# A change to a kernel

A Trainium2 kernel in raw Bass. Each change is traced through the code before it is run; then its result is given, and at the end why.

## The inputs

From the reference program:

~~~python
D_MODEL = 1024
BATCH = 1
SEQ = 256
DEPTH = 1
CHUNK = 64
POOL_GROUPS = 4
POOL_WINDOWS = (2, 4, 8, 16)
POOL_WIDTH = D_MODEL // 2
POOL_GROUP_DIM = POOL_WIDTH // POOL_GROUPS
SB_HEAD_DIM = 64
SB_HEADS = D_MODEL // 128
SB_WIDTH = SB_HEADS * SB_HEAD_DIM
SB_BLOCK = 128
MEM_LEN = 256
X_HEADS = 4
X_HEAD_DIM = D_MODEL // 16
X_WIDTH = X_HEADS * X_HEAD_DIM
N_BRANCHES = 3
D_FF = -(-8 * D_MODEL // (3 * 256)) * 256
RMS_EPS = 1e-6
IN_WIDTH = POOL_WIDTH + 3 * SB_WIDTH + X_WIDTH + N_BRANCHES * D_MODEL
HEAD_DIM = 64
MOBA_HEADS = 8
MOBA_BLOCK = 256
MOBA_TOPK = 3
DSA_HEADS = 8
DSA_MAX_TOPK = 256
IDX_HEADS = 8
IDX_DIM = 64
N_GROUPS = 4
EXPERTS_PER_GROUP = 8
N_EXPERTS = N_GROUPS * EXPERTS_PER_GROUP
EXPERT_TOPK = 2
EXPERT_FF = 512
DISPATCH_BLOCK = 256
Q_CHUNK = 128
ROPE_THETA = 10000.0
NEG = -1e30
MOBA_WIDTH = MOBA_HEADS * HEAD_DIM
DSA_WIDTH = DSA_HEADS * HEAD_DIM
IDX_SCALE = (IDX_HEADS * IDX_DIM) ** -0.5
IN_COLS = sum(IN_SIZES)
def setup_inputs(seed=0):
    out = dict(first_inputs(seed))
    for name, value in second_inputs(seed + 1).items():
        if name != "x":
            out[name + "_2"] = value
    return out
def setup_inputs(seed=0):
    import zlib
    import numpy as np
    out = dict(_drawn_inputs(seed))
    spreads = {}
    factors = {'pool_scale': 2.792,
     'norm_mem': 6.942,
     'norm_ffn_post': 3.063,
     'g_mix_2': 4.26,
     'g_ffn_2': 4.033,
     'b_group_2': 8.0,
     'b_expert_2': 16.01,
     'g_final_2': 8.093}
    for name, (base, spread) in spreads.items():
        noise = np.random.default_rng([zlib.crc32(name.encode()), seed]).standard_normal(out[name].shape)
        drawn = base * np.exp(spread * noise) if base else spread * noise
        out[name] = __import__('jax').numpy.asarray(drawn.astype(out[name].dtype))
    for name, factor in factors.items():
        out[name] = (out[name] * factor).astype(out[name].dtype)
    return out
~~~

## The kernel

This version passes the check below. Parts that the changes do not touch are left out, as marked.

~~~python
import numpy as np
import concourse.bass as bass
from concourse import mybir
F32 = mybir.dt.float32
F32R = mybir.dt.float32r
I32 = mybir.dt.int32
ACT = mybir.ActivationFunctionType
ALU = mybir.AluOpType
AX = mybir.AxisListType
P = 128
T = 256
TB = T // P
D = 1024
KC = D // P
DH = 64
# ... lines 16 to 19 left out
UC = 256
# ... lines 21 to 28 left out
SLOTS = 32
CHOICE_WARM = 10
QUAD = 4
# ... lines 32 to 80 left out
    def add(name, w, c0, kc=KC, cols=UC, k0=0, **more):
        src = w[k0 * P:(k0 + kc) * P, c0:c0 + cols].rearrange("(c p) n -> p c n", p=P)
# ... lines 83 to 106 left out
        src = down[i * UC:(i + 1) * UC, :].rearrange("(c p) n -> p c n", p=P)
# ... lines 108 to 115 left out
    src = w2.rearrange("(c p) n -> p c n", p=P)
# ... lines 117 to 139 left out
    first = {}
# ... lines 141 to 238 left out
def layers_kernel(nc, a, table, windows, out):
# ... lines 240 to 243 left out
    NF = FF // UC
# ... lines 245 to 251 left out
    SLOT_B = 4 * UNIT
    arena_at = at
    arena = put("arena", [P, 12, UNIT], F32)
    ring = arena[:, 1:4, :]
    split_at = at
    w_split = put("w_split", [P, 3, 2, UNIT], F32R)
    w_hi, w_lo = w_split[:, :, 0, :], w_split[:, :, 1, :]
# ... lines 259 to 261 left out
    x_hi, x_lo = x_both[:, :, 0, :], x_both[:, :, 1, :]
# ... lines 263 to 268 left out
    gain_rows = [put(f"gain_row{i}", [P, D], F32) for i in range(2)]
# ... lines 270 to 274 left out
    vec = put("vec", [P, 44], F32)
    ones_r = put("ones", [P, P], F32R)
    ones = ones_r[:, :].bitcast(F32)
    stat = put("stat", [P, 8, 8], F32)
    sq_part = put("sq_part", [P, TB, 4], F32)
# ... lines 280 to 290 left out
    ident = const("ident")
    temp_at = arena_at + 4 * SLOT_B
    temp_end = arena_at + 12 * SLOT_B
    where = temp_at
    def temp(name, shape, dt=F32, at_=None):
        nonlocal where
        if at_ is None:
            at_ = where
            where += 4 * int(np.prod(shape[1:]))
            assert where <= temp_end, name
        return nc.alloc_sbuf_tensor_at(name, shape, dt, offset=at_)
# ... lines 302 to 313 left out
    mk = temp("mk", [P, 2, T])
    mv = temp("mv", [P, TB, T])
    gates_at = where
    gates = temp("gates", [P, 24, T])
    win = temp("win", [P, 4, CAUSAL], at_=arena_at)
    pool_w_sb = temp("pool_w_sb", [P, 4, P])
    mixed = temp("mixed", [P, 4, T], at_=gates_at + 16384 + 1024)
    x_f = temp("x_f", [P, KC, T], at_=gates_at)
# ... lines 322 to 327 stand in the diff
    silu_g = temp("silu_g", [P, 2 * T], at_=heads_end)
    act_f = temp("act_f", [P, 2 * T], at_=heads_end + 2048)
    low_g, low_u = (temp(f"low_{n}", [P, 2 * T], at_=heads_end + 4096 + 2048 * i) for i, n in enumerate("gu"))
    where = heads_end
    kb, qb = (temp(n, [P, 4, T]) for n in ("kb", "qb"))
    vb = temp("vb", [P, TB, 512])
    ki = temp("ki", [P, T])
# ... lines 335 to 349 left out
    n3 = nc.alloc_sbuf_tensor_at("n3", [P, TB, D], F32, offset=o_at)
# ... lines 351 to 364 left out
    y_quad = moe("y_quad", [P, D], where=o_at + 16384)
# ... lines 366 to 377 left out
    one_hot = moe("one_hot", [P, TB, P])
# ... lines 379 to 384 stand in the diff
    hid_T = moe("hid_T", [P, P])
    ps = nc.alloc_psum_tensor("ps", [P, 8, 512], F32)
    bank_of, banks_of, bank_before = {}, {}, {}
# ... lines 388 to 401 left out
        bank_of[u], banks_of[u], bank_before[u] = banks[0], banks, [last_in.get(bank) for bank in banks]
        for i, bank in enumerate(banks):
# ... lines 404 to 417 left out
    third_w = [t[:, :, :].rearrange("p s (c n) -> p (s c) n", c=b // 2) for t, b in zip(third, (KC, KC, 4))]
    def sem(name):
        return nc.alloc_semaphore(name)
    landed = [sem(f"unit_landed{i}") for i in range(3)]
    hi_ready, lo_ready = sem("w_hi_ready"), sem("w_lo_ready")
# ... lines 423 to 428 stand in the diff
    in_mem, in_rows, in_ident, in_table, in_win, in_mix = (
        sem(f"in_{n}") for n in ("mem", "rows", "ident", "table", "windows", "mix"))
    in_x = [sem("in_x0"), sem("in_x1")]
# ... lines 432 to 437 left out
    row_done, f_ready, xh_ready, x_ready = sem("rstd_row_done"), sem("x_f_ready"), sem("x_hi_ready"), sem("x_ready")
# ... lines 439 to 448 left out
    sq_done, mean_done, root_done, norm_T = (sem(n) for n in ("sq_done", "mean_done", "rstd_done", "norm_T"))
    pool_w, pool_mixed, pool_p, pool_out = (sem(n) for n in ("pool_w", "pool_mixed", "pool_p", "pool_out"))
    z_done, prep_done, exp_done, mid_ready, mid_done, expo_ready, soft_full, soft_high, right_ready, o_done, pair_out = (
        sem(n) for n in ("z_done", "prep_done", "exp_done", "mid_ready", "mid_done", "expo_ready", "soft_full", "soft_high",
                         "right_ready", "o_done", "pair_out"))
# ... lines 454 to 473 left out
    e_up, e_silu, e_hid, e_hidT, e_y, e_yA = (sem(n) for n in (
# ... lines 475 to 484 stand in the diff
        return sum((x["name"] in BY_VECTOR) == vector for x in units[:u + 1]
                   if x["form"] not in ("F", "W") and x["name"] not in BY_HALF + ("merge",) + ROPED)
    def wait_out(eng, u, half=1):
# ... lines 488 to 507 left out
    first = {}
# ... lines 509 to 518 left out
            eng.wait_ge(unit_done, u + 1)
    N_ROPE = len(rope_of)
# ... lines 521 to 526 stand in the diff
    def chunks_of(x, j):
        return x[:, 4 * (j // 2):4 * (j // 2) + 4, P * (j % 2):P * (j % 2) + P]
    def in_chunks(bank):
        return ps[:, bank, :].rearrange("p (a b) -> p a b", a=4)
# ... lines 531 to 539 left out
    def _(sp):
        def load(u):
            if u >= 3:
                sp.wait_ge(lo_ready, u - 2)
            kc, cols = units[u]["kc"], units[u]["cols"]
            dst = ring[:, u % 3, 0:kc * cols].rearrange("p (c n) -> p c n", c=kc)
# ... lines 546 to 556 stand in the diff
            load(u)
        sp.dma_start(mem_tok[:, :, :], a["mem"][0].rearrange("(b p) n -> p b n", p=P)).then_inc(in_mem, 16)
# ... lines 559 to 562 left out
        with sp.Fori(2, NF - 1) as i:
            addresses = [sp.snap(i * UC), sp.snap(i * UC + FF), sp.snap(i * 2 - 2)]
            freed = [sp.snap(i * 3 + (S2 - 3 + j - 2)) for j in range(3)]
            for j in range(3):
                s = (S2 + j) % 3
                sp.wait_ge(lo_ready, freed[j])
                if j < 2:
                    dst = ring[:, s, :].rearrange("p (c n) -> p c n", c=KC)
                    src = up_v[:, :, bass.ds(addresses[j], UC)]
                else:
                    dst = ring[:, s, :].rearrange("p (c n) -> p c n", c=2)
                    src = down_v[:, bass.ds(addresses[j], 2), :]
                sp.dma_start(dst, src).then_inc(landed[s], 16)
# ... lines 576 to 578 left out
        def expert_load(e, places, which, landing):
            src = sources[which][:, bass.ds(e, 1), :, :].rearrange("p e c n -> p (e c) n")
            sp.dma_start(places[which], src).then_inc(landing, 16)
        def half_load(which, half, e=0):
            n = (KC, KC, 4)[which] // 2
            part = slice(n * half, n * half + n)
            landing = (first_half, landed_w[0])[half][which]
            sp.dma_start(even_w[which][:, part, :], sources[which][:, e, part, :]).then_inc(landing, 16)
# ... lines 587 to 621 left out
        for half in range(2):
# ... lines 623 to 650 left out
        n_pass = sp.value_load(passes_i[0:1, 0:1], min_val=1, max_val=T // SLOTS)
        with sp.If(n_pass > 1):
# ... lines 653 to 662 stand in the diff
        pool.wait_ge(half_ready, 1)
        def row_load(i, v):
            pool.dma_start(gain_rows[i][:, :], v.partition_broadcast(P)).then_inc(in_gain[i], 16)
        def inverse_root(n):
            pool.wait_ge(mean_done, mean_turn[n])
            nc.gpsimd.tensor_tensor(stat[:, n, 6:8], stat[:, n, 2:4], minus_half[:, :], ALU.pow)\
                .then_inc(root_done, 1)
        def inverse_root_by_block(n):
            event = post_event[n]
# ... lines 672 to 677 left out
        pool.wait_ge(landed[4 % 3], landings(4))
        pool.dma_start(win[:, :, :], windows).then_inc(in_win, 16)
        inverse_root(1)
        pool.wait_ge(landed[6 % 3], landings(6))
        pool.dma_start(prob_b[0][:, 0:2 * P], table[:, 0:2 * P]).then_inc(in_table, 16)
        pool.dma_start(tab[:, 0:rest - 2 * P], table[:, 2 * P:rest]).then_inc(in_table, 16)
        def add_branch(g, b, j, ended, m):
            total = g[:, 2 * j:2 * j + 2, :].rearrange("p a b -> p (a b)")
            part = g[:, 8 * b + 2 * j:8 * b + 2 * j + 2, :].rearrange("p a b -> p (a b)")
            pool.wait_ge(piece_out, m + 1)
            nc.gpsimd.tensor_tensor(total, total, part, ALU.add).then_inc(ended, 1)
# ... lines 689 to 715 left out
    def _(pe):
# ... lines 717 to 721 left out
        def unit(u):
            x = units[u]
            kc, cols, s = x["kc"], x["cols"], u % 3
# ... lines 725 to 728 left out
            pe.wait_ge(lo_ready, u + 1)
# ... lines 730 to 733 left out
            for before in bank_before[u]:
                if before is not None:
                    wait_out(pe, *before)
# ... lines 737 to 743 stand in the diff
            if u >= 2:
                pe.wait_ge(lo_ready, u + 1)
            for k in range(TB * 4):
                tb, c = (k % TB, k // TB) if u == 0 else (k // 4, k % 4)
                if j == 0 and c == 0 and bank_before[u][tb] is not None:
# ... lines 749 to 754 left out
                    turn_residual(tb)
                if u == out20 + 3 and (tb, c) == (0, 2):
# ... lines 757 to 765 stand in the diff
                             hi[:, c, :], lo[:, c, :], j == 0 and c == 0, j == 1 and c == 3)
                if j == 1 and k == 3:
                    last.then_inc(tok_half, 1)
            last.then_inc(unit_done, 1)
        def merge_unit(u, hi, lo):
            x, m0 = units[u], piece_at[u]
            kc, o = x["kc"], x["o0"]
            for i in range(len(x["js"])):
# ... lines 774 to 785 left out
                col = slice(2 * UC * (i // 2), 2 * UC * (i // 2) + 2 * UC)
# ... lines 787 to 806 left out
        def dense(x, bank, hi, lo, part_ready=None):
            kc, cols = x["kc"], x["cols"]
            a_hi, a_lo, o = x_hi, x_lo, 0
            if x["name"] in ("mk", "mv"):
                a_hi, a_lo, o = o_hi, o_lo, x.get("o0", 0)
            blocks = cols // P if x["form"] == "B" else TB
# ... lines 813 to 819 stand in the diff
                    n = 1 - n
                stop = k == kc * blocks - 1 or c == kc - 1 and not by_chunk
                if x["form"] == "A":
                    tok = slice(P * n, P * n + P)
                    last = three(ps[:, bank, cols * n:cols * n + cols], a_hi[:, o + c, tok], a_lo[:, o + c, tok],
                                 hi[:, c, :], lo[:, c, :], start, stop)
                elif x["name"] in ("g", "u"):
                    col = slice(P * n, P * n + P)
# ... lines 828 to 830 left out
                elif x["form"] == "B":
                    col = slice(P * n, P * n + P)
                    last = three(ps[:, bank, T * n:T * n + T], hi[:, c, col], lo[:, c, col],
                                 a_hi[:, o + c, :], a_lo[:, o + c, :], start, stop)
                else:
                    col = slice(P, P + 8) if n else slice(0, P)
# ... lines 837 to 839 left out
        def down(i, hi, lo):
            first, end = isinstance(i, int) and i == 0, isinstance(i, int) and i == NF - 1
            pe.wait_ge(act_ready, i + 1)
            o = 2 if end else 0
            for k in range(2 * TB):
                tb, half = divmod(k, 2)
                for c in range(2):
                    tok, col = slice(P * tb, P * tb + P), slice(512 * half, 512 * half + 512)
# ... lines 848 to 852 left out
        def triple(i):
            for j in range(3):
                x, s = units[S2 + j], (S2 + j) % 3
                pe.wait_ge(lo_ready, i * 3 + (S2 - 3 + j + 1))
# ... lines 857 to 864 left out
        after_norm = (first["p"], first["mk"], first["g"], first["kiwi"])
        def row(n):
            pe.wait_ge(root_done, mean_turn[norm_event[n]])
            for tb in range(TB):
                scale = stat[:, norm_event[n], 6 + tb:7 + tb].to_broadcast([P, P])
                last = mm(ps[:, (6, 6, 7, 2)[n], P * tb:P * tb + P], scale, ident, start=True, stop=True)
            last.then_inc(row_done, 1)
# ... lines 872 to 885 stand in the diff
                keep_warm(9, 0)
# ... lines 887 to 901 stand in the diff
                pe.wait_ge(in_rows, 80)
                pe.wait_ge(vec_ready, 1)
                nc.tensor.transpose(ps[:, 7, 0:44], rows[:, :], ident[0:44, 0:44]).then_inc(vec_T, 1)
                for g in range(4):
                    turn_over(mem_tok, g)
        def scores(k, lo):
# ... lines 908 to 910 left out
            bank = 4 + k % 2
# ... lines 912 to 922 left out
        def middle(k, lo):
# ... lines 924 to 926 left out
            m, src = ps[:, (6, 2)[k % 2], :], prob_b[k % 2]
# ... lines 928 to 961 left out
        def route_logits(r):
# ... lines 963 to 966 left out
            for c in range(4 * half, 4 * half + 4):
                last = mm(ps[:, 6 + tb, 0:36], n3T[:, r % 2, c % 4, :], w_route[:, c, :], start=c == 0,
                          stop=c == KC - 1)
# ... lines 970 to 972 left out
                last.then_inc(logit_done, 1)
        for step, *arg in plan:
# ... lines 975 to 990 stand in the diff
                row(arg[0])
                wait_out(pe, first["kiwi"])
                for tb in range(TB):
                    last = nc.tensor.transpose(ps[:, 3, 8 * tb:8 * tb + 8], score_b[0][0:8, P * tb:P * tb + P],
                                               ident[0:8, 0:8])
# ... lines 996 to 1006 left out
            elif step == "pool_window":
                wait_out(pe, first["p"] + 1)
                pe.wait_ge(in_win, 16)
                pe.wait_ge(f_ready, 1)
                for g in range(4):
                    dst = ps[:, 6, T * g:T * g + T] if g < 2 else ps[:, 7, T * (g - 2):T * (g - 2) + T]
                    col = slice(P * g, P * g + P)
# ... lines 1014 to 1016 left out
            elif step == "pool_mix":
                pe.wait_ge(in_table, 32)
                pe.wait_ge(pool_mixed, 1)
                pe.wait_ge(in_mix, 16)
# ... lines 1021 to 1172 left out
    def _(act):
        chain = [0]
        fn = nc.scalar.activation
        def link(ins):
            chain[0] += 1
            ins.then_inc(act_chain, 1)
            act.wait_ge(act_chain, chain[0])
        nc.scalar.add_instruction(mybir.InstLoadActFuncSet(act_func_set_id=EXP_AND_LN, ins=[], outs=[],
                                                           name=nc.get_next_instruction_name()))
        act.dma_start(rows[0:8, :], a["norm_mix_pre"][0].rearrange("(r n) -> r n", n=P)).then_inc(in_pre, 16)
        r = 8
# ... lines 1184 to 1190 stand in the diff
                split_one(next_split[0])
                next_split[0] += 1
        def split_one(u):
            x = units[u]
            n = x["kc"] * x["cols"]
            if u >= 3:
                act.wait_ge(unit_done, u - 2)
            act.wait_ge(landed[u % 3], landings(u))
            fn(w_hi[:, u % 3, 0:n], ring[:, u % 3, 0:n], ACT.Copy).then_inc(hi_ready, 1)
        def split_ffn(i, j):
# ... lines 1201 to 1205 left out
            act.wait_ge(landed[s], i * 16 + (landings(S2 + 3 + j + 2) - 32))
            fn(w_hi[:, s, :], ring[:, s, :], ACT.Copy).then_inc(hi_ready, 1)
        tokens = {"p": p_tok, "v": v1, "vb": vb, "va": va}
        def evacuate(u):
# ... lines 1210 to 1212 left out
            if name in tokens or name in ("gate", "gate2"):
                if j == 0:
                    return
                event = norm_event[0 if u < G0 else 3]
                act.wait_ge(root_done, mean_turn[event])
                for tb in range(TB):
                    act.wait_ge(*((unit_done, u + 1) if tb else (tok_half, wide_pair[u] + 1)))
                    dst = tokens[name][:, tb, :] if name in tokens else \
                        half_of(gates if name == "gate" else gates2, 2 * x["p"] + tb)
                    fn(dst, ps[:, banks_of[u][tb], :], ACT.Copy,
                       scale=stat[:, event, 6 + tb:7 + tb]).then_inc(tok_out, 1)
                return
            act.wait_ge(unit_done, u + 1)
            if name == "mk":
                fn(mk[:, 2 * j:2 * j + 2, :].rearrange("p a b -> p (a b)"), full, ACT.Copy).then_inc(out_act, 1)
# ... lines 1228 to 1230 left out
            elif name == "kiwi":
                act.wait_ge(sq_done, 4)
                link(fn(score_b[0][0:8, 0:T], full[0:8, T:2 * T], ACT.Copy, scale=512.0 ** -0.5))
                fn(rope_h[0][:, 0:T], full[:, 0:T], ACT.Copy).then_inc(rope_hi, 1)
            elif name in ROPED:
# ... lines 1236 to 1239 left out
                fn(rope_h[r % 2][:, :], full, ACT.Copy).then_inc(rope_hi, 1)
            else:
                raise ValueError(name)
        def squares(event, src, ready, junk=junk):
            for tb in range(TB):
# ... lines 1245 to 1259 stand in the diff
               x_f[:, 2 * g:2 * g + 2, :].rearrange("p a b -> p (a b)"), ACT.Copy).then_inc(xh_ready, 1)
        def squares_of_block(n, tb):
            act.wait_ge(h_tok[tb], 4 * (n - 2) + 4)
            ins = fn(junk[:, :], h[:, tb, :], ACT.Square, accum_out=stat[:, norm_event[n], tb:tb + 1])
            link(ins) if tb == 0 else ins.then_inc(sq_done, 1)
        def scores(k):
            s = k % 2
            if kind(k) == "sb":
# ... lines 1268 to 1272 left out
                fn(score_b[s][:, 0:CAUSAL], score_b[s][:, 0:CAUSAL], ACT.Ln, bias=1.0).then_inc(exp_done, 1)
            else:
                act.wait_ge(prep_done, k + 1)
                scale = 1.0 if kind(k) == "x" else 0.125
                c = (0, T, 2 * T) if kind(k) == "x" else (0, P, CAUSAL)
                src = ps[:, 4 + s, :] if kind(k) == "x" else score_b[s]
                for tb in range(TB):
                    ins = fn(prob_b[s][:, c[tb]:c[tb + 1]], src[:, c[tb]:c[tb + 1]], ACT.Exp,
                             bias=softmax[:, 8 * s + tb:8 * s + tb + 1], scale=scale,
                             accum_out=softmax[:, 8 * s + 2 + tb:8 * s + 3 + tb])
                    link(ins) if tb == 0 else ins.then_inc(exp_done, 1)
        def middle(k):
            if k >= 12:
                act.wait_ge(mid_done, k + 1)
                fn(right_b[k % 2][:, 0:CAUSAL], ps[:, (6, 2)[k % 2], 0:CAUSAL], ACT.Copy).then_inc(right_ready, 1)
            if kind(k) == "sb":
                act.wait_ge(expo_ready, k + 1)
                fn(right_b[k % 2][:, 0:CAUSAL], expo_b[k % 2][:, 0:CAUSAL], ACT.Exp).then_inc(right_ready, 1)
        def soft_high_part(k):
            if kind(k) == "sb":
                act.wait_ge(soft_full, k + 1)
                fn(soft_h[k % 2][:, :], score_b[k % 2][:, 0:CAUSAL], ACT.Copy).then_inc(soft_high, 1)
        used = 0
# ... lines 1296 to 1310 stand in the diff
            elif step == "memory":
                if arg[0] >= 0:
                    memory_hi(arg[0])
            elif step == "residual":
# ... lines 1315 to 1317 left out
                else:
                    for k in range(2 * TB):
# ... lines 1320 to 1324 left out
                        fn(junk[:, 0:512], ps[:, 4 + k, :], ACT.Square, accum_out=sq_part[:, tb, half:half + 1])\
                            .then_inc(sq_half, 1)
                        act.wait_ge(sq_half, k + 1)
# ... lines 1328 to 1336 stand in the diff
            elif step == "unit":
# ... lines 1338 to 1349 left out
                elif units[u]["name"] == "out2":
                    half = units[u]["p"]
                    for tb in range(TB if units[u]["j"] else 0):
                        part = h[:, tb, 512 * half:512 * half + 512]
# ... lines 1354 to 1364 left out
            elif step == "sigmoid":
                wait_out(act, (first["merge"], second_merge)[arg[0]] - 1)
                g = (gates, gates2)[arg[0]]
                for b, j in arg[1]:
                    part = g[:, 8 * b + 2 * j:8 * b + 2 * j + 2, :].rearrange("p a b -> p (a b)")
                    fn(part, part, ACT.Sigmoid).then_inc(sig_ready, 1)
# ... lines 1371 to 1419 left out
        act.wait_ge(root_done, mean_turn[moe_event])
        for tb in range(TB):
# ... lines 1422 to 1427 left out
        def quad_body(q):
            e0 = act.snap(q * QUAD) if not isinstance(q, int) else 0
            act.wait_ge(xg_half, q + 1)
            fn(xg[:, 0:4, :].rearrange("p a b -> p (a b)"), ps[:, 4, :], ACT.Copy).then_inc(xg_part, 1)
            for e in range(QUAD):
                act.wait_ge(e_up, e0 + (e + 1))
                fn(silu_e[:, :], ps[:, 6, 0:P], ACT.Silu).then_inc(e_silu, 1)
                if e == 0:
                    act.wait_ge(gt_done, q + 1)
                    fn(gate_T[:, 0:2, :].rearrange("p a b -> p (a b)"), ps[:, 4, :], ACT.Copy).then_inc(gt_ready, 1)
                act.wait_ge(e_y, e0 + (e + 1))
                fn(y_part[:, e % 2, :], ps[:, 7, 0:UC], ACT.Copy).then_inc(e_yA, 1)
        quad_body(0)
        act.wait_ge(passes_ready, 1)
        n_pass = act.value_load(passes_i[0:1, 0:1], min_val=1, max_val=T // SLOTS)
# ... lines 1443 to 1458 stand in the diff
        v = nc.vector
        def link(ins):
            chain[0] += 1
            ins.then_inc(dve_chain, 1)
            dve.wait_ge(dve_chain, chain[0])
# ... lines 1464 to 1468 left out
        def split_one(u):
            n = units[u]["kc"] * units[u]["cols"]
            dve.wait_ge(hi_ready, u + 1)
            v.tensor_tensor(w_lo[:, u % 3, 0:n], ring[:, u % 3, 0:n], w_hi[:, u % 3, 0:n].bitcast(F32),
                            ALU.subtract).then_inc(lo_ready, 1)
        def split_ffn(i, j):
# ... lines 1475 to 1478 left out
            dve.wait_ge(hi_ready, i * 3 + (S2 - 3 + j + 3))
            v.tensor_tensor(w_lo[:, s, :], ring[:, s, :], w_hi[:, s, :].bitcast(F32), ALU.subtract)\
                .then_inc(lo_ready, 1)
# ... lines 1482 to 1486 left out
        def gather_squares(event, n):
            link(v.tensor_reduce(stat[:, event, 0:2], sq_part[:, :, 0:n], AX.X, ALU.add))
            mean_square(event)
            dve.wait_ge(root_done, mean_turn[event])
        def take_row(n):
            dve.wait_ge(row_done, n + 1)
            ins = v.tensor_copy((first_row if n == 0 else rstd_row)[:, :], ps[:, (6, 6, 7, 2)[n], 0:T])
            if n == 0:
                ins.then_inc(first_kept, 1)
                dve.wait_ge(first_kept, 1)
            elif n < 3:
                link(ins)
# ... lines 1499 to 1513 stand in the diff
            dve.wait_ge(norm_T, 4 + g + 1)
            for c in (2 * g, 2 * g + 1):
                ins = v.scalar_tensor_tensor(x_f[:, c, :], ps[:, 2 + g, T * (c % 2):T * (c % 2) + T],
                                             vec[:, gain_at[1] + c:gain_at[1] + c + 1], rstd_row[:, :], ALU.mult,
# ... lines 1518 to 1524 stand in the diff
        row_twice = rstd_row[:, :].unsqueeze(1).to_broadcast([P, 2, T])
        def halves(x):
            return x.rearrange("p (a b) -> p a b", a=2)
        def mean_of_block(n, tb):
            event = post_event[n]
            link(v.tensor_reduce(stat[:, event, tb:tb + 1], sq_part[:, tb, 0:2], AX.X, ALU.add))
            v.tensor_scalar(stat[:, event, 2 + tb:3 + tb], stat[:, event, tb:tb + 1], 1.0 / D, EPS, ALU.mult, ALU.add)\
                .then_inc(post_mean, 1)
        def add_block(n, tb, *gs):
            dve.wait_ge(post_root, TB * n + tb + 1)
            for g in gs:
                cols = slice(UC * g, UC * g + UC)
# ... lines 1537 to 1549 stand in the diff
                add_block(0, 1, 0, 1, 2, 3)
                for g in range(4):
                    low(0, g)
            else:
                def gained(k):
                    tb, half = divmod(k, 2)
                    cols = slice(512 * half, 512 * half + 512)
# ... lines 1557 to 1576 left out
            dve.wait_ge(sq_done, n + 3)
# ... lines 1578 to 1684 left out
        def ffn():
# ... lines 1686 to 1703 left out
            def parts(i):
# ... lines 1705 to 1708 left out
                v.tensor_tensor(lo, act_f[:, :], hi.bitcast(F32), ALU.subtract).then_inc(act_ready, 1)
# ... lines 1710 to 1729 left out
        def take_turned(r):
# ... lines 1731 to 1734 left out
            v.tensor_tensor(n3T[:, r % 2, :, :], in_chunks(4 + r % 2),
                            vec[:, at_r:at_r + 4].unsqueeze(2).to_broadcast([P, 4, P]), ALU.mult).then_inc(route_out, 1)
# ... lines 1737 to 1739 left out
        for step, *arg in plan:
            if step == "norm" and arg[0] == 0:
# ... lines 1742 to 1754 stand in the diff
                g = arg[0]
                if g < 0:
                    dve.wait_ge(vec_T, 2)
                    link(v.tensor_copy(vec[:, 8:44], ps[:, 7, 8:44]))
                    dve.wait_ge(sq_done, 2)
                    mean_square(norm_event[1])
# ... lines 1761 to 1897 left out
        for tb in range(TB):
# ... lines 1899 to 1915 left out
        for tb in range(TB):
            link(v.max(best8[:, tb, :], masked_e[:, tb, 0:EXPERTS]))
        link(v.tensor_copy(top2[:, :, 0:2], best8[:, :, 0:2]))
        for tb in range(TB):
# ... lines 1920 to 1948 left out
        def quad_body(q, i, again=None):
# ... lines 1950 to 1964 left out
            for tb in range(TB):
                hot = one_hot[:, tb, :].rearrange("p (e s) -> p e s", e=QUAD)
                gate = gate_e[:, tb, bass.ds(at_e, QUAD)].unsqueeze(2).to_broadcast([P, QUAD, SLOTS])
                ins = v.tensor_tensor(gated_hot[:, tb, :].rearrange("p (e s) -> p e s", e=QUAD), hot, gate, ALU.mult)
            ins.then_inc(hot_ready, 1)
# ... lines 1970 to 1990 left out
        with dve.If(n_pass > 1):
            with dve.Fori(1, n_pass) as again:
                v.tensor_scalar(slot_no[:, :], slot_no[:, :], float(SLOTS), None, ALU.add).then_inc(slot_moved, 1)
                with dve.Fori(0, EXPERTS // QUAD) as i:
                    quad_body(dve.snap(again * (EXPERTS // QUAD) + i), i, again)
# ... lines 1996 to 2016 stand in the diff
        "w_in_2", "w_proj_a_2", "w_proj_b_2", "w_out_2", "g_ffn_2", "w_group_2", "b_group_2", "w_expert_2",
# ... lines 2018 to 2034 left out
~~~

## The check

Each version is built for the chip and then run in the instruction-level simulator with its race detector on. The run must end, and the outputs must be finite and agree with the reference within bounds. A version can fail by a data race, a semaphore race, a deadlock, NaN or inf, wrong values, a read of memory that it has not written, or a refusal by the build. The simulator fills memory that was never written with NaN and refuses most reads of bytes that still belong to an earlier tile.

## Change 1, to the kernel above

~~~diff
--- before.py
+++ after.py
@@ -322,6 +322,7 @@
     rstd_row = temp("rstd_row", [P, T], at_=arena_at + 6144)
     first_row = temp("first_row", [P, T], at_=arena_at + 7168)
     junk = temp("junk", [P, D], at_=temp_at)
+    junk2 = temp("junk2", [P, D], at_=temp_at + 8192)
     mem_tok = temp("mem_tok", [P, TB, D], at_=gates_at + 8192)
     rows = temp("rows", [44, P], at_=gates_at + 16384 + 5120)
     y_tok = temp("y_tok", [P, TB, D], at_=gates_at + 8192)
@@ -379,6 +380,7 @@
     gated_hot = moe("gated_hot", [P, TB, P])
     gate_T = moe("gate_T", [P, QUAD, T], where=o_at + 16384)
     y_part = moe("y_part", [P, 2, UC])
+    gated_hot_wide = y_part[:, :, :].rearrange("p a b -> p (a b)")
     xg = moe("xg", [P, KC, P])
     silu_e = moe("silu_e", [P, P])
     hid = moe("hid", [P, P])
@@ -423,6 +425,7 @@
     unit_done = sem("unit_done")
     half_in = [sem("unit0_half_in"), sem("unit1_half_in")]
     hi_half, lo_half = sem("w_hi_half"), sem("w_lo_half")
+    hi_chunk, lo_chunk = sem("w_hi_chunk"), sem("w_lo_chunk")
     tok_half, tok_out = sem("wide_half_done"), sem("wide_out")
     in_pre, vec_ready, first_kept = (sem(n) for n in ("in_pre_gain", "vec_ready", "first_row_kept"))
     out_act, out_dve = sem("unit_out_act"), sem("unit_out_dve")
@@ -475,10 +478,10 @@
         "e_up", "e_silu", "e_hid", "e_hidT", "e_y", "e_y_act"))
     gt_rest, xg_half = sem("gt_rest"), sem("xg_half")
     seeded, logit_part = sem("residual_seeded"), sem("logit_part")
-    sq_low, gain_high, sq_all = sem("final_sq_low"), sem("final_gain_high"), sem("final_sq_all")
+    sq_low, sq_all, last_kept = sem("final_sq_low"), sem("final_sq_all"), sem("final_kept")
     comb_done = sem("comb_done")
     fin_gain, fin_out = sem("final_gain"), sem("final_out")
-    fin_ready = [sem("final_ready0"), sem("final_ready1")]
+    fin_ready = [[sem(f"final_ready{tb}{i}") for i in range(2)] for tb in range(TB)]
     def landings(u):
         return 16 * sum(len(units[v]["src"]) for v in range(u % 3, u + 1, 3))
     def outs(u, vector):
@@ -521,6 +524,18 @@
     gain_at, route_gain = (0, 8, 20, 28), 36
     norm_event, post_event, moe_event, last_event = (0, 1, 3, 5), (2, 4), 6, 7
     out0, out20 = first["out"], first["out2"]
+    x_before = (0, KC, KC + 4, 2 * KC + 4)
+    other_bank = 1 - bank_of[first["kiwi"]]
+    def turn_place(n, c):
+        alone = {0: (2, 3, 6, 7), 2: (2, 3, 6, 7), 3: (2, 3)}[n]
+        if c < len(alone):
+            return alone[c], 0
+        return {2: other_bank, 4: 4, 6: 5}[c // 2 * 2], T * (c % 2)
+    def turned(n, c):
+        bank, col = turn_place(n, c)
+        return ps[:, bank, col:col + T]
+    def pair_end(n, c):
+        return c + 1 if c < (2 if n == 3 else 4) else c // 2 * 2 + 2
     mean_turn = {event: n + 1 for n, event in enumerate((0, 1, 3, 5, 6, 7))}
     def half_of(g, j):
         return g[:, 2 * j:2 * j + 2, :].rearrange("p a b -> p (a b)")
@@ -546,11 +561,13 @@
             for c0, c1, src in units[u]["src"]:
                 sp.dma_start(dst[:, :, c0:c1], src).then_inc(landed[u % 3], 16)
         sp.dma_start(ident, table[:, TABLE["ident"][0]:TABLE_W]).then_inc(in_ident, 16)
-        for tb in range(TB):
-            sp.dma_start(h[:, tb, :], a["x"][0, P * tb:P * tb + P, :]).then_inc(in_x[tb], 16)
+        x_v = a["x"][0].rearrange("(b p) n -> p b n", p=P)
         for u in range(2):
             dst = ring[:, u, :].rearrange("p (c n) -> p c n", c=KC // 2)
             for half, landing in enumerate((half_in[u], landed[u])):
+                if u == 0:
+                    cols = slice(512 * half, 512 * half + 512)
+                    sp.dma_start(h[:, :, cols], x_v[:, :, cols]).then_inc(in_x[half], 16)
                 part = slice(2 * half, 2 * half + 2)
                 sp.dma_start(dst[:, part, :], units[u]["src"][0][2][:, part, :]).then_inc(landing, 16)
         for u in range(2, 4):
@@ -653,10 +670,11 @@
             with sp.Fori(1, n_pass) as again:
                 stream(again, 0)
             sp.nop()
-        for tb in range(TB):
-            sp.wait_ge(fin_ready[tb], 1)
-            sp.dma_start(out[0, P * tb:P * tb + P, :], n3[:, tb, :]).then_inc(fin_out, 16)
-        sp.wait_ge(fin_out, 32)
+        for i in (1, 0):
+            sp.wait_ge(fin_ready[1][i], 1)
+            cols = slice(512 * i, 512 * i + 512)
+            sp.dma_start(out[0, P:T, cols], n3[:, 1, cols]).then_inc(fin_out, 16)
+        sp.wait_ge(fin_out, 64)
     @block.gpsimd
     def _(pool):
         nc.gpsimd.memset(minus_half[:, :], -0.5).then_inc(half_ready, 1)
@@ -737,7 +755,7 @@
             part_ready = None
             if u in after_norm:
                 n = after_norm.index(u)
-                part_ready = lambda c: pe.wait_ge(x_ready, 4 * n + c // 2 + 1)
+                part_ready = lambda c: pe.wait_ge(x_ready, x_before[n] + (c // 2 if n == 1 else c) + 1)
             dense(x, bank_of[u], hi, lo, part_ready).then_inc(unit_done, 1)
         def wide_unit(u, hi, lo):
             j = units[u]["j"]
@@ -757,9 +775,14 @@
                     route_logits(1)
                 if u == out20 + 3 and (tb, c) == (1, 2):
                     turn_residual(2)
-                if u < 2 and tb == 0 and c % 2 == 0:
-                    pe.wait_ge(*((lo_ready, u + 1) if c else (lo_half, u + 1)))
-                    pe.wait_ge(x_ready, 2 * u + c // 2 + 1)
+                if u == 0 and tb == 0:
+                    if c == 2:
+                        turn_tokens(1)
+                    pe.wait_ge(*((lo_ready, 1) if c == 3 else (lo_chunk, c + 1)))
+                    pe.wait_ge(x_ready, c + 1)
+                if u == 1 and tb == 0 and c % 2 == 0:
+                    pe.wait_ge(*((lo_ready, 2) if c else (lo_half, 1)))
+                    pe.wait_ge(x_ready, c + 6)
                 tok = slice(P * tb, P * tb + P)
                 in_hi, in_lo = (sum_hi2, sum_lo2) if u >= out20 else (x_hi, x_lo)
                 last = three(ps[:, banks_of[u][tb], :], in_hi[:, 4 * j + c, tok], in_lo[:, 4 * j + c, tok],
@@ -813,7 +836,7 @@
             by_chunk = part_ready is not None
             for k in range(kc * blocks):
                 n, c = (k % blocks, k // blocks) if by_chunk else (k // kc, k % kc)
-                if by_chunk and n == 0 and c % 2 == 0:
+                if by_chunk and n == 0:
                     part_ready(c)
                 start = c == 0 and (n == 0 or not by_chunk)
                 if x["form"] == "K" and c == kc - 1:
@@ -872,14 +895,21 @@
         def keep_warm(n, bank):
             for _ in range(n):
                 mm(ps[:, bank, 0:P], ones, ones, start=True, stop=True)
-        def turn_block(src, g, tb):
+        def turn_block(src, g, tb, n=None):
             for c in (2 * g, 2 * g + 1):
-                last = nc.tensor.transpose(ps[:, 2 + g, T * (c % 2) + P * tb:T * (c % 2) + P * tb + P],
-                                           src[:, tb, P * c:P * c + P], ident)
+                bank, col = (2 + g, T * (c % 2)) if n is None else turn_place(n, c)
+                last = nc.tensor.transpose(ps[:, bank, col + P * tb:col + P * tb + P], src[:, tb, P * c:P * c + P], ident)
             return last
         def turn_over(src, g):
             turn_block(src, g, 0)
             turn_block(src, g, 1).then_inc(norm_T, 1)
+        def turn_tokens(half):
+            pe.wait_ge(in_x[half], 16)
+            for g in (2 * half, 2 * half + 1):
+                if g == 1:
+                    pe.wait_ge(vec_ready, 1)
+                turn_block(h, g, 0, 0)
+                turn_block(h, g, 1, 0).then_inc(norm_T, 1)
         def norm(n):
             if n == 0:
                 pe.wait_ge(ones_ready, 1)
@@ -887,15 +917,7 @@
                 pe.wait_ge(in_ident, 16)
                 pe.wait_ge(in_pre, 16)
                 nc.tensor.transpose(ps[:, 7, 0:8], rows[0:8, :], ident[0:8, 0:8]).then_inc(vec_T, 1)
-                for tb in range(TB):
-                    pe.wait_ge(in_x[tb], 16)
-                    for g in range(4):
-                        for c in (2 * g, 2 * g + 1):
-                            last = nc.tensor.transpose(
-                                ps[:, 2 + g, T * (c % 2) + P * tb:T * (c % 2) + P * tb + P],
-                                h[:, tb, P * c:P * c + P], ident)
-                        if tb == 1:
-                            last.then_inc(norm_T, 1)
+                turn_tokens(0)
                 keep_warm(8, 0)
             else:
                 pe.wait_ge(in_mem, 16)
@@ -975,16 +997,16 @@
             if step == "norm":
                 norm(arg[0])
             elif step == "residual":
-                spare = (5, 0)[arg[0]]
+                spare = (5, 1 - other_bank)[arg[0]]
                 keep_warm(4, spare)
                 for g in range(4):
                     if g == 2:
                         keep_warm(2, spare)
                     pe.wait_ge(h_tok[0], 4 * arg[0] + g + 1)
-                    turn_block(h, g, 0)
+                    turn_block(h, g, 0, arg[0] + 2)
                 for g in range(4):
                     pe.wait_ge(h_tok[1], 4 * arg[0] + g + 1)
-                    turn_block(h, g, 1).then_inc(norm_T, 1)
+                    turn_block(h, g, 1, arg[0] + 2).then_inc(norm_T, 1)
             elif step == "first_row":
                 row(0)
             elif step == "row":
@@ -1184,7 +1206,6 @@
         for name, n in (("norm_mem", 8), ("pool_scale", 4), ("norm_ffn_pre", 8), ("g_mix_2", 8), ("g_ffn_2", 8)):
             act.dma_start(rows[r:r + n, :], a[name][0].rearrange("(r n) -> r n", n=P)).then_inc(in_rows, 16)
             r += n
-        act.dma_start(pool_w_sb[:, :, :], a["w_pool_mix"][0].rearrange("g c d -> c g d")).then_inc(in_mix, 16)
         next_split = [0]
         def split(u):
             while next_split[0] <= min(u, U - 1):
@@ -1245,15 +1266,20 @@
                 ready(tb)
                 ins = fn(junk[:, :], src[:, tb, :], ACT.Square, accum_out=stat[:, event, tb:tb + 1])
                 link(ins) if tb == 0 else ins.then_inc(sq_done, 1)
-        def first_hi(g):
+        def first_hi(c):
+            g = c // 2
             act.wait_ge(norm_T, g + 1)
-            for c in (2 * g, 2 * g + 1):
-                ins = fn(x_hi[:, c, :], ps[:, 2 + g, T * (c % 2):T * (c % 2) + T], ACT.Copy, scale=vec[:, c:c + 1])
-            ins.then_inc(xh_ready, 1)
+            fn(x_hi[:, c, :], turned(0, c), ACT.Copy, scale=vec[:, c:c + 1]).then_inc(xh_ready, 1)
+        def split_chunk(c):
+            part = slice(512 * c, 512 * c + 512)
+            act.wait_ge((half_in[0], landed[0])[c // 2], 16)
+            fn(w_hi[:, 0, part], ring[:, 0, part], ACT.Copy).then_inc(hi_chunk if c < 3 else hi_ready, 1)
         def split_half(u, half):
             part = slice(UNIT // 2 * half, UNIT // 2 * half + UNIT // 2)
             act.wait_ge((half_in[u], landed[u])[half], 16)
             fn(w_hi[:, u, part], ring[:, u, part], ACT.Copy).then_inc((hi_half, hi_ready)[half], 1)
+        def square_block(event, src, tb):
+            return fn(junk[:, :], src[:, tb, :], ACT.Square, accum_out=stat[:, event, tb:tb + 1])
         def memory_hi(g):
             act.wait_ge(f_ready, g + 1)
             fn(o_hi[:, 2 * g:2 * g + 2, :].rearrange("p a b -> p (a b)"),
@@ -1296,15 +1322,19 @@
         for step, *arg in plan:
             if step == "norm" and arg[0] == 0:
                 act.wait_ge(vec_ready, 1)
-                for g in range(2):
-                    first_hi(g)
-                    split_half(0, g)
-                for g in range(2, 4):
-                    first_hi(g)
                 for half in range(2):
+                    for c in (2 * half, 2 * half + 1):
+                        first_hi(c)
+                        split_chunk(c)
+                for half in range(2):
+                    first_hi(4 + 2 * half)
+                    first_hi(5 + 2 * half)
                     split_half(1, half)
                 next_split[0] = 2
-                squares(norm_event[0], h, lambda tb: act.wait_ge(in_x[tb], 16))
+                act.wait_ge(in_x[0], 16)
+                act.wait_ge(in_x[1], 16)
+                square_block(norm_event[0], h, 0).then_inc(sq_done, 1)
+                act.dma_start(pool_w_sb[:, :, :], a["w_pool_mix"][0].rearrange("g c d -> c g d")).then_inc(in_mix, 16)
             elif step == "norm":
                 act.wait_ge(in_mem, 16)
                 squares(norm_event[1], mem_tok, lambda tb: None)
@@ -1328,9 +1358,8 @@
                 for g in range(4):
                     act.wait_ge(norm_T, 4 * n + g + 1)
                     for c in (2 * g, 2 * g + 1):
-                        ins = fn(x_hi[:, c, :], ps[:, 2 + g, T * (c % 2):T * (c % 2) + T], ACT.Copy,
-                                 scale=vec[:, gain_at[n] + c:gain_at[n] + c + 1])
-                    ins.then_inc(xh_ready, 1)
+                        fn(x_hi[:, c, :], turned(n, c), ACT.Copy,
+                           scale=vec[:, gain_at[n] + c:gain_at[n] + c + 1]).then_inc(xh_ready, 1)
                 if arg[0] == 1:
                     squares_of_block(n, 0)
                 squares_of_block(n, 1)
@@ -1443,16 +1472,21 @@
         with act.Fori(1, n_pass * (EXPERTS // QUAD)) as q:
             quad_body(q)
         act.wait_ge(comb_done, n_pass * EXPERTS)
+        for i, tb in ((0, 0), (0, 1), (1, 0)):
+            if i:
+                act.wait_ge(last_kept, 1)
+            ins = fn(y_quad[:, 512 * i:512 * i + 512].rearrange("p (a b) -> p a b", a=2),
+                     ps[:, 2 * i:2 * i + 2, T * tb:T * tb + T], ACT.Square, accum_out=sq_part[:, tb, i:i + 1])
+            ins.then_inc(sq_all, 1) if i else link(ins)
+            if (i, tb) == (0, 1):
+                act.nop().then_inc(sq_low, 1)
+        act.wait_ge(root_done, mean_turn[last_event])
         for i in range(2):
-            if i:
-                act.wait_ge(gain_high, 1)
-            for tb in range(TB):
-                ins = fn(y_quad[:, 512 * i:512 * i + 512].rearrange("p (a b) -> p a b", a=2),
-                         ps[:, 2 * i:2 * i + 2, T * tb:T * tb + T], ACT.Square, accum_out=sq_part[:, tb, i:i + 1])
-                link(ins) if tb == 0 else ins.then_inc((sq_low, sq_all)[i], 1)
-        act.wait_ge(root_done, mean_turn[last_event])
-        act.wait_ge(fin_gain, 1)
-        fn(n3[:, 0, :], n3[:, 0, :], ACT.Copy, scale=stat[:, last_event, 6:7]).then_inc(fin_ready[0], 1)
+            act.wait_ge(fin_gain, i + 1)
+            cols = slice(512 * i, 512 * i + 512)
+            fn(n3[:, 0, cols], n3[:, 0, cols], ACT.Copy, scale=stat[:, last_event, 6:7]).then_inc(fin_ready[0][i], 1)
+            act.wait_ge(fin_ready[0][i], 1)
+            act.dma_start(out[0, 0:P, cols], n3[:, 0, cols]).then_inc(fin_out, 16)
     @block.vector
     def _(dve):
         chain = [0]
@@ -1499,15 +1533,18 @@
             else:
                 ins.then_inc(row_kept, 1)
                 dve.wait_ge(row_kept, 1)
-        def first_low(g):
-            dve.wait_ge(xh_ready, g + 1)
-            for c in (2 * g, 2 * g + 1):
-                ins = v.scalar_tensor_tensor(x_lo[:, c, :], ps[:, 2 + g, T * (c % 2):T * (c % 2) + T], vec[:, c:c + 1],
-                                             x_hi[:, c, :].bitcast(F32), ALU.mult, ALU.subtract)
-            ins.then_inc(x_ready, 1)
+        def first_low(c):
+            dve.wait_ge(xh_ready, pair_end(0, c))
+            v.scalar_tensor_tensor(x_lo[:, c, :], turned(0, c), vec[:, c:c + 1],
+                                   x_hi[:, c, :].bitcast(F32), ALU.mult, ALU.subtract).then_inc(x_ready, 1)
+        def split_chunk(c):
+            part = slice(512 * c, 512 * c + 512)
+            dve.wait_ge(*((hi_chunk, c + 1) if c < 3 else (hi_ready, 1)))
+            v.tensor_tensor(w_lo[:, 0, part], ring[:, 0, part], w_hi[:, 0, part].bitcast(F32), ALU.subtract)\
+                .then_inc(lo_chunk if c < 3 else lo_ready, 1)
         def split_half(u, half):
             part = slice(UNIT // 2 * half, UNIT // 2 * half + UNIT // 2)
-            dve.wait_ge((hi_half, hi_ready)[half], u + 1)
+            dve.wait_ge((hi_half, hi_ready)[half], u + half)
             v.tensor_tensor(w_lo[:, u, part], ring[:, u, part], w_hi[:, u, part].bitcast(F32), ALU.subtract)\
                 .then_inc((lo_half, lo_ready)[half], 1)
         def memory_full(g):
@@ -1518,7 +1555,7 @@
                                              ALU.mult)
                 link(ins) if c % 2 == 0 else ins.then_inc(f_ready, 1)
         def memory_lo(g):
-            dve.wait_ge(xh_ready, 4 + g + 1)
+            dve.wait_ge(xh_ready, x_before[1] + g + 1)
             part = slice(2 * g, 2 * g + 2)
             v.tensor_tensor(flat(o_lo[:, part, :]), flat(x_f[:, part, :]), flat(o_hi[:, part, :]).bitcast(F32),
                             ALU.subtract).then_inc(x_ready, 1)
@@ -1537,13 +1574,12 @@
                 v.scalar_tensor_tensor(h[:, tb, cols], y_tok[:, tb, cols], stat[:, post_event[n], 6 + tb:7 + tb],
                                        h[:, tb, cols], ALU.mult, ALU.add).then_inc(h_tok[tb], 1)
         def low(n, g):
-            dve.wait_ge(xh_ready, 4 * (n + 2) + g + 1)
             for c in (2 * g, 2 * g + 1):
                 at_c = gain_at[n + 2] + c
-                ins = v.scalar_tensor_tensor(x_lo[:, c, :], ps[:, 2 + g, T * (c % 2):T * (c % 2) + T],
-                                             vec[:, at_c:at_c + 1], x_hi[:, c, :].bitcast(F32), ALU.mult,
-                                             ALU.subtract)
-            ins.then_inc(x_ready, 1)
+                dve.wait_ge(xh_ready, x_before[n + 2] + pair_end(n + 2, c))
+                v.scalar_tensor_tensor(x_lo[:, c, :], turned(n + 2, c),
+                                       vec[:, at_c:at_c + 1], x_hi[:, c, :].bitcast(F32), ALU.mult,
+                                       ALU.subtract).then_inc(x_ready, 1)
         def post(n):
             if n == 0:
                 wait_out(dve, out0 + 3)
@@ -1742,13 +1778,18 @@
                 dve.wait_ge(vec_T, 1)
                 v.tensor_copy(vec[:, 0:8], ps[:, 7, 0:8]).then_inc(vec_ready, 1)
                 dve.wait_ge(vec_ready, 1)
-                for g in range(2):
-                    first_low(g)
-                    split_half(0, g)
-                for g in range(2, 4):
-                    first_low(g)
-                    split_half(1, g - 2)
+                for c in range(4):
+                    first_low(c)
+                    split_chunk(c)
+                for half in range(2):
+                    first_low(4 + 2 * half)
+                    first_low(5 + 2 * half)
+                    split_half(1, half)
                 next_split[0] = 2
+                dve.wait_ge(in_x[0], 16)
+                dve.wait_ge(in_x[1], 16)
+                link(v.tensor_tensor_reduce(out=junk2[:, :], in0=h[:, 1, :], in1=h[:, 1, :], scale=1.0, scalar=0.0,
+                                            op0=ALU.mult, op1=ALU.add, accum_out=stat[:, norm_event[0], 1:2]))
                 dve.wait_ge(sq_done, 1)
                 mean_square(norm_event[0])
             elif step == "memory":
@@ -1996,21 +2037,28 @@
             dve.nop()
         dve.wait_ge(in_gain[1], 32)
         dve.wait_ge(comb_done, n_pass * EXPERTS)
-        for i in (1, 0):
-            if i == 0:
-                dve.wait_ge(sq_low, 1)
+        def piece_of(tb, i):
             cols = slice(512 * i, 512 * i + 512)
-            for tb in range(TB):
-                ins = v.tensor_tensor(n3[:, tb, cols].rearrange("p (a b) -> p a b", a=2),
-                                      ps[:, 2 * i:2 * i + 2, T * tb:T * tb + T],
-                                      gain_rows[1][:, cols].rearrange("p (a b) -> p a b", a=2), ALU.mult)
-            ins.then_inc((fin_gain, gain_high)[i], 1)
+            return (n3[:, tb, cols].rearrange("p (a b) -> p a b", a=2), ps[:, 2 * i:2 * i + 2, T * tb:T * tb + T],
+                    gain_rows[1][:, cols].rearrange("p (a b) -> p a b", a=2))
+        dst, src, gain = piece_of(1, 1)
+        v.tensor_copy(dst, src).then_inc(last_kept, 1)
+        dve.wait_ge(last_kept, 1)
+        link(v.tensor_tensor_reduce(out=gated_hot_wide, in0=n3[:, 1, 512:1024], in1=n3[:, 1, 512:1024], scale=1.0,
+                                    scalar=0.0, op0=ALU.mult, op1=ALU.add, accum_out=sq_part[:, 1, 1:2]))
+        dve.wait_ge(sq_low, 1)
+        dst, src, gain = piece_of(0, 0)
+        v.tensor_tensor(dst, src, gain, ALU.mult).then_inc(fin_gain, 1)
         dve.wait_ge(sq_all, 1)
-        dve.wait_ge(fin_gain, 1)
         link(v.tensor_reduce(stat[:, last_event, 0:2], sq_part[:, :, 0:2], AX.X, ALU.add))
         mean_square(last_event)
+        dst, src, gain = piece_of(0, 1)
+        v.tensor_tensor(dst, src, gain, ALU.mult).then_inc(fin_gain, 1)
         dve.wait_ge(root_done, mean_turn[last_event])
-        v.tensor_scalar(n3[:, 1, :], n3[:, 1, :], stat[:, last_event, 7:8], None, ALU.mult).then_inc(fin_ready[1], 1)
+        for i in (1, 0):
+            dst, src, gain = piece_of(1, i)
+            v.scalar_tensor_tensor(dst, dst if i else src, stat[:, last_event, 7:8], gain, ALU.mult, ALU.mult)\
+                .then_inc(fin_ready[1][i], 1)
     block_cm.__exit__(None, None, None)
 _INS = ["x", "mem", "norm_mix_pre", "w_in", "w_pool_mix", "pool_scale", "w_pool_o", "w_sb_o", "norm_mem", "w_mem_kv",
         "w_x_o", "w_out", "norm_mix_post", "norm_ffn_pre", "w_ffn_in", "w_ffn_out", "norm_ffn_post", "g_mix_2",
~~~

### Trace

1. Inventory of the diff, in order.
 - `junk2` at `temp_at + 8192`, 4096 B; `gated_hot_wide`, a flat view of `y_part`.
 - Semaphores `hi_chunk`, `lo_chunk`, `last_kept`, four `fin_ready`; `gain_high` goes.
 - `x_before`, `other_bank`, `turn_place`, `turned`, `pair_end`.
 - SP: x loaded by column halves into `h`, interleaved with unit 0; two output DMAs for rows 128 to 255; the wait becomes 64.
 - PE: `x_ready` counts per chunk, `turn_tokens`, new transpose banks, spare bank of residual 1.
 - ACT: `first_hi(c)`, `split_chunk`, one block square, `pool_w_sb` load moved, new final tail with two output DMAs.
 - DVE: the matching lows, `tensor_tensor_reduce` for block 1, new final tail.

2. Placement of `junk2`. It occupies temp_at+8192 to +12288. `mem_tok` is loaded early and starts at `gates_at + 8192`. `mk` and `mv` (2048 B each) precede `gates_at`, so `mem_tok` starts no lower than temp_at+12288. The two regions can touch but not overlap. The `prob_b` and `tab` loads wait for unit 6 to land; `load(6)` waits `lo_ready` 4, which DVE reaches only after the linked `junk2` write. `p_tok` waits `root_done`, also later. No overlap in time.

3. First-norm banks. `turn_place(0,c)` gives c0..c3 → 2, 3, 6, 7 and c4,5 → 4, c6,7 → 5. Does the chunk 3 transpose destroy the gain columns in `ps[:, 7, 0:8]`? `if g == 1: pe.wait_ge(vec_ready, 1)` stands before it, and DVE's copy raises `vec_ready`. `keep_warm(8, 0)` writes bank 0 only.

4. Bank conflicts between ACT and DVE. DVE reads chunk 0 (bank 2) at `xh_ready` 1 while ACT goes to bank 3. Chunk 3 waits for 4, after which ACT moves to bank 4. Chunk 4 waits for `pair_end` = 6, so ACT has left bank 4 before DVE reads it. Chunk 6 waits for 8. PE raises `norm_T` only after both blocks of a pair. Each bank has one user at a time.

5. Unit 0 as a possible deadlock. PE at c=0 needs `lo_chunk` 1 and `x_ready` 1; at c=1 both at 2. ACT needs `norm_T` 1 and 2 for chunks 0 to 3, given by `turn_tokens(0)`. At k=4 (c=2, tb=0) PE runs `turn_tokens(1)` once, needing only `in_x[1]`, which SP queues without a wait; then it waits for `lo_chunk` 3. At c=3 it waits for `lo_ready` 1, raised by DVE's fourth chunk. ACT's `first_hi(4)` waits `norm_T` 3, given before PE's c=2 waits. No cycle forms.

6. Unit 1. `hi_half` and `lo_half` are raised only once now; DVE waits `u + half`, that is `hi_half` 1 and `hi_ready` 2. PE waits `lo_half` 1 with `x_ready` 6, then `lo_ready` 2 with 8. Chunks 4 to 7 are covered in pairs.

7. Later counts. The norms contribute 8, 4, 8, 8, so the starts are 0, 8, 12, 20, which is `x_before`. `memory_lo` waits 8+g+1, and mk waits 8+c//2+1. Norm 2 ends at 20 and norm 3 at 28. In norm 3, chunk 2 waits `pair_end` = 4, matching the shared `other_bank`. For kiwi, `part_ready(7)` precedes the swap `n = 1 - n`. These sums agree.

8. Are banks 6 and 7 overwritten too early? `row(0)` in bank 6 waits `root_done`, which follows all eight lows in DVE order. `norm(1)` has no printed `x_ready` wait, and it writes banks the old code also held x in; its safety comes from PE passing unit 1's `x_ready` waits first. The plan order is omitted, but the old bank use required the same order, which now also covers bank 7. `row(2)` in bank 7 follows `low(0, g)` for all g and the later mean. In residual 0 the first `h_tok` follows DVE's reads of the output banks 6 and 7, so those are drained.

9. Residual 1 uses 2, 3, `other_bank`, 4, 5. Banks 4 and 5 were already used there for chunks 4 to 7. `other_bank` is free while kiwi fills its own bank; a later unit there follows PE's wait for `x_ready` 28. The assignment making kiwi's bank 0 or 1 is in omitted lines, so nothing is concluded from it.

10. Squares of x. ACT writes `stat[:, 0, 0:1]`, DVE `stat[:, 0, 1:2]` through a linked instruction; both wait for both halves of x. DVE then waits `sq_done` 1 before the mean. Each norm still raises `sq_done` once. `pool_w_sb` loads later, but `pool_mix` still waits `in_mix` 16.

11. Final PSUM reads. ACT squares banks 0,1 for both blocks while DVE copies block 1 from banks 2,3. ACT enters banks 2,3 after `last_kept`; DVE's next PSUM read, banks 0,1, waits `sq_low`. Could the nop signal early? Both preceding squares passed through `link`, which waits their completion, so it cannot, despite the Trainium skill's warning about increments on trailing nops. DVE returns to banks 2,3 only after `sq_all`.

12. Final data. The four `sq_part` entries come from ACT (three) and DVE (one, linked), all before `tensor_reduce`. `gated_hot_wide` has 512 columns, equal to its inputs; `comb_done` ends the expert use of `y_part`. Block 0 halves are gained under `fin_gain` 1 and 2. Block 1 upper is the raw copy times scale and gain; its lower half reads PSUM with the same factors. No gain is applied twice. The operands are F32, with at most one PSUM tensor per DVE instruction.

13. Output. ACT waits each `fin_ready[0][i]` before its DMA, and SP each `fin_ready[1][i]`. Four DMAs give 4·16 = 64, and the only wait on `fin_out` asks for the total, so increments from two queues cannot meet a partial wait.

14. Forecast. No fault follows from the printed lines. The riskiest new access is the use of banks 6 and 7 for x chunks beside the gain columns and rows; `vec_ready` and the `root_done` order close it. Remaining doubt lies in the omitted bank assignment and the builder's handling of `tensor_tensor_reduce`. The version should pass.

Verdict before the run: it passes the check (chance of passing: 77 in 100).

### Result

The version passed the check. It also gave the right result on a Trainium2 chip.

## Why change 1 passed

A near version failed with a data race:

~~~text
PsumBankConflict: PSUM bank conflict (core 0): DVE READ(ps) and the earlier Activation READ(ps) both use PSUM bank 2, partitions 0-31, and nothing orders them: the earlier instruction is Activation instruction #9 and engine DVE is only synchronized with Activation instructions through #7.
Prior Instruction I-5067 : ACT Activation wait:S[norm_T]>=1 out=[dt.float32r@x_both_51_set+512:[[4096, 128], [1, 256]]] in=[dt.float32@ps_set+1280:[[4096, 128], [1, 256]], 0, dt.float32@vec_59_set+1:[[44, 128], [1, 1]], 0] func=ActivationFunctionType.Copy  update:S[x_hi_ready]++1
[cut]
~~~

From that version to this one (the hunks that bear on the fault; 3 others are left out):

~~~diff
--- before.py
+++ after.py
@@ -526,4 +526,15 @@
     out0, out20 = first["out"], first["out2"]
     x_before = (0, KC, KC + 4, 2 * KC + 4)
+    other_bank = 1 - bank_of[first["kiwi"]]
+    def turn_place(n, c):
+        alone = {0: (2, 3, 6, 7), 2: (2, 3, 6, 7), 3: (2, 3)}[n]
+        if c < len(alone):
+            return alone[c], 0
+        return {2: other_bank, 4: 4, 6: 5}[c // 2 * 2], T * (c % 2)
+    def turned(n, c):
+        bank, col = turn_place(n, c)
+        return ps[:, bank, col:col + T]
+    def pair_end(n, c):
+        return c + 1 if c < (2 if n == 3 else 4) else c // 2 * 2 + 2
     mean_turn = {event: n + 1 for n, event in enumerate((0, 1, 3, 5, 6, 7))}
     def half_of(g, j):
@@ -885,8 +896,8 @@
             for _ in range(n):
                 mm(ps[:, bank, 0:P], ones, ones, start=True, stop=True)
-        def turn_block(src, g, tb):
+        def turn_block(src, g, tb, n=None):
             for c in (2 * g, 2 * g + 1):
-                last = nc.tensor.transpose(ps[:, 2 + g, T * (c % 2) + P * tb:T * (c % 2) + P * tb + P],
-                                           src[:, tb, P * c:P * c + P], ident)
+                bank, col = (2 + g, T * (c % 2)) if n is None else turn_place(n, c)
+                last = nc.tensor.transpose(ps[:, bank, col + P * tb:col + P * tb + P], src[:, tb, P * c:P * c + P], ident)
             return last
         def turn_over(src, g):
@@ -896,5 +907,8 @@
             pe.wait_ge(in_x[half], 16)
             for g in (2 * half, 2 * half + 1):
-                turn_over(h, g)
+                if g == 1:
+                    pe.wait_ge(vec_ready, 1)
+                turn_block(h, g, 0, 0)
+                turn_block(h, g, 1, 0).then_inc(norm_T, 1)
         def norm(n):
             if n == 0:
@@ -1256,6 +1270,5 @@
             g = c // 2
             act.wait_ge(norm_T, g + 1)
-            fn(x_hi[:, c, :], ps[:, 2 + g, T * (c % 2):T * (c % 2) + T], ACT.Copy, scale=vec[:, c:c + 1])\
-                .then_inc(xh_ready, 1)
+            fn(x_hi[:, c, :], turned(0, c), ACT.Copy, scale=vec[:, c:c + 1]).then_inc(xh_ready, 1)
         def split_chunk(c):
             part = slice(512 * c, 512 * c + 512)
@@ -1522,6 +1535,6 @@
                 dve.wait_ge(row_kept, 1)
         def first_low(c):
-            dve.wait_ge(xh_ready, c + 1)
-            v.scalar_tensor_tensor(x_lo[:, c, :], ps[:, 2 + c // 2, T * (c % 2):T * (c % 2) + T], vec[:, c:c + 1],
+            dve.wait_ge(xh_ready, pair_end(0, c))
+            v.scalar_tensor_tensor(x_lo[:, c, :], turned(0, c), vec[:, c:c + 1],
                                    x_hi[:, c, :].bitcast(F32), ALU.mult, ALU.subtract).then_inc(x_ready, 1)
         def split_chunk(c):
@@ -1564,6 +1577,6 @@
             for c in (2 * g, 2 * g + 1):
                 at_c = gain_at[n + 2] + c
-                dve.wait_ge(xh_ready, x_before[n + 2] + c + 1)
-                v.scalar_tensor_tensor(x_lo[:, c, :], ps[:, 2 + g, T * (c % 2):T * (c % 2) + T],
+                dve.wait_ge(xh_ready, x_before[n + 2] + pair_end(n + 2, c))
+                v.scalar_tensor_tensor(x_lo[:, c, :], turned(n + 2, c),
                                        vec[:, at_c:at_c + 1], x_hi[:, c, :].bitcast(F32), ALU.mult,
                                        ALU.subtract).then_inc(x_ready, 1)
~~~

The easiest place to break is the hand-off of transposed x from ACT to DVE, counted per chunk. The near version put chunks 0 and 1 in one bank (`ps[:, 2 + c // 2, ...]`), and DVE waited only `dve.wait_ge(xh_ready, c + 1)`. For chunk 0 that wait is met by 1, while ACT's read for chunk 1 is still unordered. The message shows that read: `ps_set+1280` is 1024 + 256, bank 2, second half. DVE's partner instruction is not named; it is likely `first_low(0)`.

The rule comes from the message and the Trainium skill's PSUM page: two engines may not access one bank and quadrant together, reads against reads included, even at different columns.

Here `turn_place` gives chunks 0 to 3 of norm 0 the banks 2, 3, 6 and 7, so waiting for c + 1 is enough. Chunks 4, 5 and 6, 7 still share banks 4 and 5, and `pair_end` makes DVE wait for 6 and 8. `low` does the same for norms 2 and 3; in norm 3, chunks 2 and 3 share `other_bank` and wait for 4 above the base. The old code had both engines work by pairs, with one `xh_ready` increment after both reads.

Bank 7 also holds gain columns in norm 0. `pe.wait_ge(vec_ready, 1)` before group 1 keeps chunk 3 off them until DVE has copied them.

The trace in hindsight. The forecast was right. Step 4 decided it: one bank per early chunk, and waits of 6 and 8 for the shared ones. Step 7 carried this to norm 3. 

Step 8 rests on left-out lines for the plan order before `norm(1)`, and infers that the old order "now also covers bank 7". Step 9 leaves kiwi's bank open, and step 12 takes the end of the expert use of `y_part` from `comb_done`, whose increments are not printed. The pass shows that the build accepts `tensor_tensor_reduce` and that the simulator found no conflict in those places. The chip run gave the right result. Step 14 ranked banks 6 and 7 as the riskiest access, while the near run failed on the shared pair in bank 2.

To carry over. When a hand-off between ACT and DVE is made finer than a PSUM bank, check that the reader waits until the other engine has finished every piece in that bank, unless the other engine's later pieces there wait for the reader in turn, even if both only read. Where pieces get banks of their own instead, check what else those banks hold at that time.
